# A change to a kernel

A Trainium2 kernel in raw Bass. Each change is traced through the code before it is run; then its result is given, and at the end why.

## The inputs

From the reference program:

~~~python
D_MODEL = 1024
BATCH = 1
SEQ = 256
DEPTH = 2
BRANCH_W = 512
N_BRANCH = 3
CONV_K = 3
POOL_WINDOWS = (2, 4, 8, 16)
N_POOL_GROUPS = 4
POOL_GROUP_W = BRANCH_W // N_POOL_GROUPS
N_HEADS = 8
N_KV_HEADS = 2
HEAD_DIM = 64
KV_W = N_KV_HEADS * HEAD_DIM
WINDOW = 128
BLOCK = 128
ROPE_THETA = 10000.0
NEG_INF = -1e30
D_FF = 3584
N_EXPERTS = 8
TOP_K = 2
D_FF_EXPERT = 1792
PLE_DIM = 256
EPS = 1e-6
OFF_CONV_C = BRANCH_W
OFF_CONV_U = 2 * BRANCH_W
OFF_POOL = 3 * BRANCH_W
OFF_Q = OFF_POOL + BRANCH_W
OFF_K = OFF_Q + N_HEADS * HEAD_DIM
OFF_V = OFF_K + KV_W
OFF_GATE = OFF_V + KV_W
D_IN = OFF_GATE + N_BRANCH * D_MODEL
kernel_name = 'hybrid_conv_pool_swa_moe_trunk'
_drawn_inputs = setup_inputs
def setup_inputs(seed: int = 0) -> dict:
    key = jax.random.key(seed)
    ks = jax.random.split(key, 24)
    def nrm(k, shape, scale):
        return jax.random.normal(k, shape, jnp.float32) * scale
    def gain(k, shape):
        return 1.0 + 0.01 * jax.random.normal(k, shape, jnp.float32)
    n_dense = (DEPTH + 1) // 2
    n_moe = DEPTH // 2
    return {
        'x': nrm(ks[0], (BATCH, SEQ, D_MODEL), 1.0),
        'p': nrm(ks[1], (DEPTH, BATCH, SEQ, PLE_DIM), 1.0),
        'positions': jnp.broadcast_to(jnp.arange(SEQ, dtype=jnp.int32), (BATCH, SEQ)),
        'norm_mix_g': gain(ks[2], (DEPTH, D_MODEL)),
        'w_in': nrm(ks[3], (DEPTH, D_MODEL, D_IN), D_MODEL ** -0.5),
        'conv_w': nrm(ks[4], (DEPTH, CONV_K, BRANCH_W), CONV_K ** -0.5),
        'pool_w': nrm(ks[5], (DEPTH, N_POOL_GROUPS, POOL_GROUP_W, POOL_GROUP_W), POOL_GROUP_W ** -0.5),
        'pool_scale': 1.0 + 0.1 * jax.random.normal(ks[6], (DEPTH, BRANCH_W), jnp.float32),
        'attn_sinks': nrm(ks[7], (DEPTH, N_HEADS), 1.0),
        'w_branch': nrm(ks[8], (DEPTH, N_BRANCH, BRANCH_W, D_MODEL), BRANCH_W ** -0.5),
        'w_out': nrm(ks[9], (DEPTH, D_MODEL, D_MODEL), D_MODEL ** -0.5),
        'norm_ffn_g': gain(ks[10], (DEPTH, D_MODEL)),
        'ffn_w_gu': nrm(ks[11], (n_dense, D_MODEL, 2 * D_FF), D_MODEL ** -0.5),
        'ffn_w_down': nrm(ks[12], (n_dense, D_FF, D_MODEL), D_FF ** -0.5),
        'moe_router': nrm(ks[13], (n_moe, D_MODEL, N_EXPERTS), D_MODEL ** -0.5),
        'moe_w_gu': nrm(ks[14], (n_moe, N_EXPERTS, D_MODEL, 2 * D_FF_EXPERT), D_MODEL ** -0.5),
        'moe_w_down': nrm(ks[15], (n_moe, N_EXPERTS, D_FF_EXPERT, D_MODEL), D_FF_EXPERT ** -0.5),
        'norm_ple_g': gain(ks[16], (DEPTH, D_MODEL)),
        'ple_w_proj': nrm(ks[17], (DEPTH, PLE_DIM, D_MODEL), PLE_DIM ** -0.5),
        'ple_w_gate': nrm(ks[18], (DEPTH, D_MODEL, D_MODEL), D_MODEL ** -0.5),
        'final_norm_g': gain(ks[19], (D_MODEL,)),
    }
def setup_inputs(seed=0):
    import zlib
    import numpy as np
    out = dict(_drawn_inputs(seed))
    spreads = {}
    factors = {'norm_mix_g': 2.716,
     'attn_sinks': 19.205,
     'norm_ffn_g': 13.046,
     'norm_ple_g': 200.0,
     'final_norm_g': 182.558,
     'p': 3.937,
     'ple_w_proj': 3.944,
     'ple_w_gate': 5.795}
    for name, (base, spread) in spreads.items():
        noise = np.random.default_rng([zlib.crc32(name.encode()), seed]).standard_normal(out[name].shape)
        drawn = base * np.exp(spread * noise) if base else spread * noise
        out[name] = __import__('jax').numpy.asarray(drawn.astype(out[name].dtype))
    for name, factor in factors.items():
        out[name] = (out[name] * factor).astype(out[name].dtype)
    return out
~~~

## The kernel

This version passes the check below. Parts that the changes do not touch are left out, as marked.

~~~python
from contextlib import ExitStack
import numpy as np
import concourse.bass as bass
from concourse import mybir
F32 = mybir.dt.float32
F32R = mybir.dt.float32r
I32 = mybir.dt.int32
U32 = mybir.dt.uint32
ALU = mybir.AluOpType
ACT = mybir.ActivationFunctionType
AX = mybir.AxisListType
P = 128
D = 1024
SEQ = 256
NB = SEQ // P
KD = D // P
# ... lines 17 to 19 left out
HEADS, KV_HEADS, HD = 8, 2, 64
HALF = HD // 2
D_FF = 3584
EXPERTS = 8
# ... lines 24 to 54 left out
NTH_Y = {0: 0, 1: 1, 3: 2, 4: 3, 6: 4}
# ... lines 56 to 58 left out
DENSE_F = D_FF // 512
DENSE_TILES = tuple(("gate" if j < 2 else "up", 0, j % 2) for j in range(4)) + tuple(
    (("gate", "up", "down")[j // 2], f - (j > 3), j % 2) for f in range(1, DENSE_F) for j in range(6)) + (
    ("down", DENSE_F - 1, 0), ("down", DENSE_F - 1, 1))
# ... lines 63 to 76 stand in the diff
AT_WEIGHTS = (6, 9, 12)
QUAD_STEPS = tuple((i, b, nh) for i, b in QUAD_ORDER for nh in range(2))
# ... lines 79 to 89 left out
def trunk(nc, x, p, positions, norm_mix_g, w_in, conv_w, pool_w, pool_scale, attn_sinks, w_branch,
# ... lines 91 to 93 left out
    with ctx:
        def sb(name, shape, dt=F32):
            return ctx.enter_context(nc.sbuf_tensor(name, shape, dt))
        def sem(name):
            return ctx.enter_context(nc.semaphore(name))
# ... lines 99 to 101 left out
        Y = sb("Y", [P, NB, D])
# ... lines 103 to 115 left out
        sg = sb("sg", [P, NB, 512])
        tmp = sb("tmp", [P, D])
# ... lines 118 to 126 left out
        ident = sb("ident", [P, P])
# ... lines 128 to 159 left out
        more_i = sb("more_i", [P, 1], I32)
# ... lines 161 to 170 stand in the diff
        pick = sb("pick", [P, 6, NB, 2])
# ... lines 172 to 180 stand in the diff
        p_sb = upool[:, 0:NB, 16:]
        first_g = logit_col[0:KD, 0:P]
        first_pT = sc[:, :].rearrange("p (k n) -> p k n", k=2)
        first_wp = raw[:, RAW - 1, :].rearrange("p (k n) -> p k n", k=2)
        c_sb = Y[:, 1, :].rearrange("p (c n) -> p c n", c=CH)
        pooled = sg[:, :, :].rearrange("p b n -> p (b n)").rearrange("p (c n) -> p c n", c=CH)
# ... lines 187 to 193 left out
        xe = br[:, 4:6, :].rearrange("p s (k n) -> p s k n", k=KD)
# ... lines 195 to 197 left out
        aT_tail = hTf[:, 3 * D:3 * D + 512].rearrange("p (s k n) -> p s k n", s=2, k=2)
# ... lines 199 to 206 stand in the diff
        hi_ready, lo_ready, tile_used = sem("hi_ready"), sem("lo_ready"), sem("tile_used")
# ... lines 208 to 220 left out
        ms_ready, rstd_ready, y_ready = sem("ms_ready"), sem("rstd_ready"), sem("y_ready")
# ... lines 222 to 239 left out
        gu_done, down_done = sem("gu_done"), sem("down_done")
        silu_ready = [sem(f"silu_ready{i}") for i in range(3)]
        act_ready = [sem(f"act_ready{i}") for i in range(3)]
# ... lines 243 to 254 stand in the diff
        lists_ready = [None] + [sem(f"lists_ready{i}") for i in (1, 2)]
        route_done = [None] + [sem(f"route_done{i}") for i in (1, 2)]
        slots_ready = [None] + [sem(f"slots_ready{i}") for i in (1, 2)]
        rows_landed = [None] + [sem(f"rows_landed{i}") for i in (1, 2)]
        gathered = [None] + [sem(f"gathered{i}") for i in (1, 2)]
        xe_hi = [None] + [sem(f"xe_hi{i}") for i in (1, 2)]
        xe_lo = [None] + [sem(f"xe_lo{i}") for i in (1, 2)]
# ... lines 262 to 287 left out
        def wait_product(eng, b, last, signal, n, t, i=0, per=0, stream=1):
# ... lines 289 to 297 left out
        def tokens(b):
            return slice(b * P, (b + 1) * P)
        def cols(nh):
            return slice(nh * 512, (nh + 1) * 512)
        def scores_of(u):
# ... lines 303 to 308 stand in the diff
            return ps[:, b0:b0 + 2, :]
# ... lines 310 to 315 left out
        def _(sp):
            def fetch(t, parts, i=0, per=0, stream=1):
                land, _, lo, _ = STREAMS[stream]
                if t >= RAW:
                    sp.wait_ge(lo, t - RAW + 1 + i * per)
                for dst, src in parts:
# ... lines 322 to 330 stand in the diff
                        c0 = f * 512 + (D_FF if kind == "up" else 0)
                        fetch(t, [(raw_slot(t, 512), rows(ffn_w_gu[0], 4 * part, 4, c0, 512))])
            def experts(stream, t0):
                with sp.Fori(0, EXPERTS) as e:
                    gu = moe_w_gu[0, bass.ds(e, 1)].rearrange("e k n -> (e k) n")
                    dn = moe_w_down[0, bass.ds(e, 1)].rearrange("e k n -> (e k) n")
# ... lines 337 to 349 left out
            def first_rows_of(k):
                sp.dma_start(first_wp[:, k, :], ple_w_proj[0, k * P:(k + 1) * P, :]).then_inc(wp_in[k], 16)
            sp.dma_start(p_sb, p[0, 0].rearrange("(b p) n -> p b n", p=P)).then_inc(p_in[0], 16)
            for k in range(2):
                first_rows_of(k)
                sp.dma_start(X[:, k, :], x[0, k * P:(k + 1) * P, :]).then_inc(x_in[k], 16)
            sp.dma_start(first_g, norm_mix_g[0].rearrange("(k p) -> k p", p=P)).then_inc(g_first, 16)
            for l in range(DEPTH):
                t = LAYER_T0[l]
                w = w_in[l]
                if l == 0:
                    for k in range(PIECES):
                        land = (first_in[k], 16) if k < PIECES - 1 else (landed[0], 32)
                        sp.dma_start(raw_slot(0, 512)[:, k, :], rows(w, k, 1, OFF_Q, 512)[:, 0, :]).then_inc(*land)
# ... lines 364 to 366 left out
                for j, c0 in enumerate(CHAN_COLS):
                    u = t + T_CHAN + j
                    if u == RAW - 1:
                        sp.wait_ge(proj_done, NB)
# ... lines 371 to 383 left out
                if l:
# ... lines 385 to 388 left out
                    sp.wait_ge(routed, 1)
                    more = sp.value_load(more_i[0:1, 0:1], min_val=0, max_val=1)
                    with sp.If(more > 0):
                        sp.wait_ge(lo_ready, u + 1)
                        for land in landed2:
                            sp.sem_inc(land, 32 * (BODY_TILES // RAW))
# ... lines 395 to 405 left out
        def _(pool):
# ... lines 407 to 444 left out
            def rms(n):
                for b in range(NB):
                    pool.wait_ge(ms_ready, 2 * (NB * n + b + 1))
                    if n == 0:
                        pool.tensor_scalar(rstd[:, b:b + 1], ms[:, b, 0:1], EPS, None, ALU.add).then_inc(ms_plus, 1)
# ... lines 450 to 455 left out
                if n == 0:
# ... lines 457 to 459 left out
                    for b in range(NB):
                        pool.wait_ge(proj_out, b + 1)
                        pool.dma_start(proj_rows[b * P:(b + 1) * P, :], spare[b]).then_inc(proj_kept, 16)
                    pool.wait_ge(y_ready, 2 * NB)
# ... lines 464 to 471 left out
                if n in NTH_Y and NTH_Y[n] + 1 < len(gains):
                    pool.wait_ge(y_ready, 2 * NB * (NTH_Y[n] + 1))
                    pool.dma_start(g_row[:, :], on_all(gains[NTH_Y[n] + 1])).then_inc(g_in, 16)
            done = [4]
            def chain(ins):
                done[0] += 1
                ins.then_inc(pool_step, 1)
                pool.wait_ge(pool_step, done[0])
            def pooling(l):
                pool.wait_ge(tables, 2)
                for g in range(CH):
# ... lines 483 to 486 left out
                    for k in range(g + 1):
                        dst = wsum[:, k % 2, :]
                        chain(pool.tensor_tensor(dst[:, 16:], src[:, 16:], src[:, 16 - w:16 - w + SEQ],
                                                 ALU.add))
# ... lines 491 to 493 left out
                    chain(pool.tensor_tensor(mean[:, 16:15 + w], src[:, 16:15 + w], rcount[:, 0:w - 1],
# ... lines 495 to 522 stand in the diff
                pool.wait_ge(ye_stored[s], 16 + i * 16)
                pool.sem_inc(rows_free[s], 1)
            def picks(s):
                for n, (b, k) in enumerate(((0, 0), (0, 1), (1, 0), (1, 1))):
# ... lines 527 to 530 left out
                    pool.indirect_dma_start(Y[:, n % 2, :], None, ye_rows[s][:, :], bass.IndirectOffsetOnAxis(
                        pick_row[:, s - 1, b, k:k + 1], 0)).then_inc(picks_in[n % 2], 16)
# ... lines 533 to 539 stand in the diff
                    pool.wait_ge(gathered[s], 2 + e * 2)
                    rows_of(s, e + 1)
# ... lines 542 to 544 left out
                if s == 1:
                    pool.wait_ge(gathered[1], 2 * EXPERTS)
                picks(s)
# ... lines 548 to 555 stand in the diff
                        pool.wait_ge(routed, 1)
                        more = pool.value_load(more_i[0:1, 0:1], min_val=0, max_val=1)
# ... lines 558 to 573 left out
        def _(act):
            def split_hi(t, i=0, per=0, stream=1):
# ... lines 576 to 580 left out
                act.activation(buffer(t, 0), raw[:, t % RAW, :], ACT.Copy).then_inc(hi, 1)
            def turn_hi(n, places=None):
                for at, (b, half) in enumerate(turn_order(n)):
# ... lines 584 to 590 left out
                    elif places is None or at in places:
                        act.wait_ge(turned, 4 * n + at + 1)
                        act.activation(hT[:, 0, 4 * half:4 * half + 4, b * P:(b + 1) * P],
                                       ps[:, turn_bank(n, b, half), :].rearrange("p (k n) -> p k n", k=4),
                                       ACT.Copy).then_inc(hT_hi, 1)
            def gate_rows_hi(piece):
# ... lines 597 to 600 left out
                ks = slice(2 * piece, 2 * piece + 2)
                act.activation(hT[:, 0, ks, tokens(0)],
                               ps[:, GATE_BANKS[piece], 0:256].rearrange(
                                   "p (k n) -> p k n", k=2), ACT.Copy).then_inc(hT_hi if piece else last_hi, 1)
            def last_rows_hi(piece):
# ... lines 606 to 609 left out
                ks = slice(4 + 2 * piece, 6 + 2 * piece)
                act.activation(hT[:, 0, ks, P:2 * P],
                               ps[:, LAST_BANKS[piece], 0:256].rearrange(
                                   "p (k n) -> p k n", k=2), ACT.Copy).then_inc(hT_hi if piece else last_hi, 1)
# ... lines 614 to 629 left out
            def mean_square(b, nh, ready, count, into=None):
                act.wait_ge(ready, count)
                act.activation(Y[:, b, cols(nh)] if into is None else into, X[:, b, cols(nh)], ACT.Square, scale=D ** -0.5,
                               accum_out=ms[:, b, nh:nh + 1]).then_inc(ms_ready, 1)
            def weight_exp():
                act.wait_ge(sel_ready, 3)
                act.wait_ge(rstd_ready, NB * 5)
                for b in range(NB):
# ... lines 638 to 643 stand in the diff
                               ).then_inc(proj_out, 1)
            def hold_proj(b):
                act.wait_ge(proj_done, b + 1)
                act.activation(halves(spare[b]), two_banks(FIRST_PROJ_BANKS[b]), ACT.Copy
                               ).then_inc(proj_out, 1)
            def p_hi(bank):
# ... lines 650 to 664 left out
            def dense(t0):
                for j in range(DENSE_N):
                    for f in range(DENSE_F):
# ... lines 668 to 675 stand in the diff
                    elif j + 2 == DENSE_N:
                        split_gate_hi(0, 0)
                    for f in range(DENSE_F):
                        if j == gate_tile(f) + 2:
# ... lines 680 to 691 stand in the diff
                    if j == AT_LAST:
                        act.wait_ge(used, t0 + j + i * BODY_TILES)
                        act.activation(sg[:, 0, 0:256], ps[:, 4, 0:256], ACT.Silu).then_inc(silu_ready[s], 1)
                        if not last:
                            gather_hi(s, 0, 2 + i * 2)
                    if j in AT_EVICT:
                        act.wait_ge(a_turned[s], AT_EVICT.index(j) + 1 + i * (LAST_F + 1))
# ... lines 699 to 704 left out
                    if j in AT_SILU:
                        act.wait_ge(used, t0 + j + i * BODY_TILES)
                        act.activation(sg[:, 0, :], ps[:, 4, :], ACT.Silu).then_inc(silu_ready[s], 1)
                    if j == AT_LAST:
                        act.wait_ge(a_turned[s], LAST_F + 1 + i * (LAST_F + 1))
                        act.activation(aT_tail[:, 0], ps[:, 7, 0:SEQ].rearrange("p (k n) -> p k n", k=2),
                                       ACT.Copy).then_inc(aT_hi[s], 1)
                        if not last:
                            gather_hi(s, 1, 2 + i * 2)
                    if last and s == 1 and j == AT_SILU[1]:
                        act.wait_ge(gT_turned, 1)
                        act.activation(GT[:, :], ps[:, 7, 0:SEQ], ACT.Copy).then_inc(gT_ready, 1)
                for nh in range(2):
# ... lines 718 to 721 left out
                    if last and s == 1:
                        act.activation(ye[:, 0, cols(nh)], ps[:, nh, :], ACT.Copy).then_inc(ye_hi, 1)
                    else:
                        act.wait_ge(rows_free[s], 1 + i)
                        act.activation(rows_out[:, cols(nh)], ps[:, nh, :], ACT.Copy).then_inc(down_free[s], 1)
            def experts(s, t0):
                if s == 2:
                    act.wait_ge(tile_used, LAYER_T0[1] + T_PLE[1])
                    act.sem_inc(hi_ready2, BODY_TILES)
# ... lines 731 to 738 stand in the diff
                else:
# ... lines 740 to 750 left out
            def first_norm(nh):
                act.wait_ge(rstd_ready, NB)
                act.wait_ge(y_ready, 2)
                act.activation(Y[:, 1, cols(nh)], X[:, 1, cols(nh)], ACT.Copy, scale=rstd[:, 1:2]
                               ).then_inc(y_ready, 1)
# ... lines 756 to 764 left out
            act.activation(g_mix_col[:, :], ps[:, 7, 0:KD], ACT.Copy).then_inc(g_taken, 1)
# ... lines 766 to 779 left out
            for l in range(DEPTH):
# ... lines 781 to 789 left out
                for b in range(NB):
                    wait_product(act, b, NB - 1, kv_done, l + 1, t0 + 2)
                    act.activation(v_sb[:, b, :], ps[:, 2 + b, P:2 * P], ACT.Copy).then_inc(v_ready, 1)
# ... lines 793 to 843 left out
                if l == 0:
                    act.wait_ge(router_lo, 1)
                    act.activation(router_split[:, :, 0], router_sb[:, :, :], ACT.Copy).then_inc(router_hi, 1)
# ... lines 847 to 854 left out
                if l == 0:
                    for nh in range(2):
                        mean_square(1, nh, x_out, nh + 3)
# ... lines 858 to 863 stand in the diff
                        last_rows_hi(piece)
# ... lines 865 to 899 left out
                for b in range(NB):
# ... lines 901 to 910 left out
                    if l:
                        act.wait_ge(y_ready, 2 * (NB * NTH_Y[6] + b) + 1)
# ... lines 913 to 921 left out
        def _(dve):
            done = [0]
            def chain(ins):
                done[0] += 1
                ins.then_inc(dve_step, 1)
                dve.wait_ge(dve_step, done[0])
# ... lines 928 to 962 left out
            def turn_lo(n, places=None):
                for at, (b, half) in enumerate(turn_order(n)):
# ... lines 965 to 973 left out
                    elif places is None or at in places:
                        dve.wait_ge(hT_hi, 4 * n + at + 1)
                        ks = slice(4 * half, 4 * half + 4)
# ... lines 977 to 980 left out
            def gate_rows_lo(piece):
# ... lines 982 to 985 left out
                ks = slice(2 * piece, 2 * piece + 2)
# ... lines 987 to 991 left out
            def last_rows_lo(piece):
# ... lines 993 to 996 left out
                ks = slice(4 + 2 * piece, 6 + 2 * piece)
# ... lines 998 to 1040 left out
            def values_lo(l, b):
                dve.wait_ge(att_hi, 2 * l + b + 1)
                dve.tensor_tensor(brv[:, 5, :, tokens(b)], ps[:, 2, :].rearrange("p (c n) -> p c n", c=CH),
                                  brv[:, 4, :, tokens(b)].bitcast(F32), ALU.subtract).then_inc(att_lo, 1)
# ... lines 1045 to 1076 left out
            def build_lists(s):
                for b in range(NB):
                    for k in range(2):
                        ins = dve.tensor_scalar(list_hot[:, 2 * b + k, :], slot_row[:, :], place2[:, s - 1, b, k:k + 1],
                                                None, ALU.is_equal)
# ... lines 1082 to 1116 stand in the diff
                        for b in range(NB):
                            for nh in range(2):
                                wait_half(dve, b, nh, down_done, 0, t0 + DENSE_N - 1)
# ... lines 1120 to 1126 left out
            def add_pick(s, n):
                b, k = n // 2, n % 2
                dve.wait_ge(picks_in[n % 2], 16 * (2 * (s - 1) + n // 2 + 1))
                dve.scalar_tensor_tensor(out=X[:, b, :], in0=Y[:, n % 2, :],
                                         scalar=pick_w[:, s - 1, b, k:k + 1], in1=X[:, b, :],
                                         op0=ALU.mult, op1=ALU.add).then_inc(picks_used, 1)
                dve.wait_ge(picks_used, 4 * (s - 1) + n + 1)
            def expert(s, t0, i, last):
                used = STREAMS[s][3]
# ... lines 1136 to 1143 stand in the diff
                        dve.wait_ge(used, t0 + j + i * BODY_TILES)
                        dve.tensor_tensor(tmp[:, 0:512], ps[:, 5, :], sg[:, 0, :], ALU.mult
                                          ).then_inc(act_ready[s], 1)
                    if j == AT_LAST:
                        dve.wait_ge(silu_ready[s], LAST_F + 1 + i * (LAST_F + 1))
                        dve.tensor_tensor(tmp[:, 0:256], ps[:, 4, 256:512], sg[:, 0, 0:256], ALU.mult
                                          ).then_inc(act_ready[s], 1)
                        if not last:
                            gather_lo(s, 0, 2 + i * 2)
                    if j in AT_EVICT:
                        dve.wait_ge(aT_hi[s], AT_EVICT.index(j) + 1 + i * (LAST_F + 1))
                        dve.tensor_tensor(aT_moe[:, 1], ps[:, 6, :].rearrange("p (k n) -> p k n", k=4),
                                          aT_moe[:, 0].bitcast(F32), ALU.subtract).then_inc(aT_lo[s], 1)
# ... lines 1157 to 1166 left out
                    if j == AT_LAST:
                        dve.wait_ge(aT_hi[s], LAST_F + 1 + i * (LAST_F + 1))
                        dve.tensor_tensor(aT_tail[:, 1], ps[:, 7, 0:SEQ].rearrange("p (k n) -> p k n", k=2),
                                          aT_tail[:, 0].bitcast(F32), ALU.subtract).then_inc(aT_lo[s], 1)
# ... lines 1171 to 1174 left out
                if last and s == 1:
                    over = dve.value_load(more_i[0:1, 0:1], min_val=0, max_val=1)
                    for nh in range(2):
                        dve.wait_ge(ye_hi, nh + 1)
                        dve.tensor_tensor(ye[:, 1, cols(nh)], ps[:, nh, :], ye[:, 0, cols(nh)].bitcast(F32),
                                          ALU.subtract).then_inc(ye_lo, 1)
                    return over
            def token_weights():
# ... lines 1183 to 1186 left out
                last = EXPERTS - 1
# ... lines 1188 to 1210 left out
            def experts(s, t0):
                if s == 2:
                    build_lists(2)
                    take_lists(2)
                    dve.sem_inc(lo_ready2, BODY_TILES)
# ... lines 1216 to 1222 stand in the diff
                    for e in range(EXPERTS - 1):
# ... lines 1224 to 1247 left out
            def take_off(period, bits, count):
                chain(dve.tensor_scalar(turns[:, 0], ang[:, 0], 1.0 / period, 12582912.0, ALU.mult, ALU.add))
                chain(dve.tensor_scalar(turns[:, 0], turns[:, 0], -12582912.0, None, ALU.add))
                for part in parts(period, bits, count):
                    chain(dve.scalar_tensor_tensor(out=ang[:, 0], in0=turns[:, 0], scalar=-part, in1=ang[:, 0],
                                                   op0=ALU.mult, op1=ALU.add))
            def piece_lo(k):
# ... lines 1255 to 1257 left out
                    dve.wait_ge(hi_ready, 1)
# ... lines 1259 to 1266 stand in the diff
                                  ).then_inc(y_ready, 1)
            dve.wait_ge(x_in[1], 16)
            dve.tensor_tensor_reduce(out=Y[:, 1, :], in0=X[:, 1, :], in1=X[:, 1, :], scale=1.0 / D, scalar=0.0,
                                     op0=ALU.mult, op1=ALU.add, accum_out=ms[:, 1, 0:1]).then_inc(ms_ready, 2)
# ... lines 1271 to 1525 left out
        def _(pe):
# ... lines 1527 to 1571 left out
            def att_scores(l, u):
# ... lines 1573 to 1578 left out
                for i in range(nh):
                    h = h0 + i
                    rows = slice(h % 2 * HD, (h % 2 + 1) * HD)
# ... lines 1582 to 1594 left out
            def att_values(l, u):
# ... lines 1596 to 1603 left out
                for i in range(8):
# ... lines 1605 to 1607 left out
                    rows = slice(h % 2 * HD, (h % 2 + 1) * HD)
# ... lines 1609 to 1631 left out
            def turn_dense(f):
                for b in range(NB):
                    pe.wait_ge(act_ready[0], NB * f + b + 1)
                    for k in range(4):
                        ins = pe.transpose(ps[:, 6 + b, k * P:(k + 1) * P],
                                           tmp[:, b * 512 + k * P:b * 512 + (k + 1) * P], ident[:, :])
                    ins.then_inc(a_turned[0], 1)
# ... lines 1639 to 1649 left out
            def dense(t0):
                first_gate(t0)
                for j, (kind, f, part) in enumerate(DENSE_TILES):
# ... lines 1653 to 1656 left out
                    if kind == "down" and f < DENSE_F - 1:
                        for b in range(NB):
                            if part == 0:
                                pe.wait_ge(aT_lo[0], NB * f + b + 1)
                            ins = down_part(t, f, part, b)
                        ins.then_inc(tile_used, 1)
                    elif kind == "down" and part:
                        for b in range(NB):
                            for i in range(2):
                                pe.wait_ge(aT_lo[0], NB * f + b + 1)
# ... lines 1667 to 1671 left out
                    elif kind != "down":
                        for b in range(NB):
# ... lines 1674 to 1680 stand in the diff
                                              part + k == 0, part == 1 and k == 3)
# ... lines 1682 to 1690 stand in the diff
                    for k in range(2):
# ... lines 1692 to 1697 stand in the diff
                    pe.wait_ge(y_ready, 2 * (NB * NTH_Y[4] + 1) + half + 1)
                    for k in range(4):
                        at = 4 * half + k
                        for b in range(NB):
                            ins = pe.matmul(ps[:, 6 + half, k * P:(k + 1) * P], Y[:, b, at * P:(at + 1) * P],
                                            G[:, b, :].bitcast(F32), start=b == 0, stop=b == NB - 1)
                    ins.then_inc(gathered[1], 1)
            def turn_act(s, f, i, last):
                pe.wait_ge(act_ready[s], f + 1 + i * (LAST_F + 1))
# ... lines 1707 to 1711 left out
                ins.then_inc(a_turned[s], 1)
            def expert(s, t0, i, last):
                _, _, lo, used = STREAMS[s]
                for j, (kind, f, part) in enumerate(EXPERT_TILES):
                    t = t0 + j
                    pe.wait_ge(lo, t + 1 + i * BODY_TILES)
                    if kind == "down":
                        if part == 0:
                            pe.wait_ge(aT_lo[s], f + 1 + i * (LAST_F + 1))
# ... lines 1721 to 1733 left out
                    else:
                        if f == 0 and kind == "gate":
                            pe.wait_ge(xe_lo[s], part + 1 + i * 2)
                        if f and part == 0 and kind != "up":
                            pe.wait_ge(silu_ready[s], f + i * (LAST_F + 1))
                        for k in range(4):
                            for m, (sl, sr) in enumerate(((0, 0), (0, 1), (1, 0))):
                                ins = pe.matmul(ps[:, 5 if kind == "up" else 4, :], xe[:, sl, 4 * part + k, :],
                                                slot(t, sr, 512)[:, k, :], start=part + k + m == 0,
                                                stop=part == 1 and k == 3 and m == 2)
                    ins.then_inc(used, 1)
                    if j == AT_ROUTE and last and s == 1:
                        pe.wait_ge(g_ready, 2)
                        for b in range(NB):
                            ins = pe.transpose(ps[:, 7, tokens(b)], G[:, b, :].bitcast(F32), ident[:, :])
# ... lines 1749 to 1754 stand in the diff
                                    start=k == 0, stop=k == 1)
# ... lines 1756 to 1786 left out
            def logit_rows(b):
                pe.wait_ge(route_step, b + 1)
                pe.matmul(ps[:, LOGIT_BANKS[b], P:P + EXPERTS], logit_col[:, tokens(b)], halves_sum[:, :],
                          start=True, stop=True).then_inc(logit_done, 1)
# ... lines 1791 to 1796 stand in the diff
                expert(s, t0, EXPERTS - 1, True)
# ... lines 1798 to 1835 left out
            pe.transpose(ps[:, 7, 0:KD], first_g, ident[0:KD, 0:KD]).then_inc(p_turned, 1)
# ... lines 1837 to 2030 left out
~~~

## The check

Each version is built for the chip and then run in the instruction-level simulator with its race detector on. The run must end, and the outputs must be finite and agree with the reference within bounds. A version can fail by a data race, a semaphore race, a deadlock, NaN or inf, wrong values, a read of memory that it has not written, or a refusal by the build. The simulator fills memory that was never written with NaN and refuses most reads of bytes that still belong to an earlier tile. The race detector takes semaphore waits and drains, with what follows from them, as order. Queue order serves between TensorE's matmuls and transposes, except in the row-tile case below; on another engine it does not order a compute instruction's write after an earlier compute instruction's read, whatever the distance. It also counts as data races, when nothing orders them, two engines on one PSUM bank and 32-partition quadrant, reads included; two matmuls from different row tiles of one tiling mode into one bank and quadrant; and two Pool instructions in which different Q7 cores both read or both write the same 16 partitions, the cores being counted from each operand's start partition. A wait on an engine's compute instruction covers its earlier compute instructions. Most reads of SBUF or PSUM bytes last written under another tensor's name are refused, padding included.

## Change 1, to the kernel above

~~~diff
--- before.py
+++ after.py
@@ -63,14 +63,16 @@
 DENSE_N = len(DENSE_TILES)
 def gate_tile(f):
     return 6 * f - 2 if f else 0
+def act_tile(f):
+    return gate_tile(f) + 4
 def turn_tile(f):
-    return gate_tile(f + 1) if f < DENSE_F - 1 else DENSE_N - 4
+    return gate_tile(f + 1) + 2 if f < DENSE_F - 1 else DENSE_N - 4
 LAST_F = 3
 EXPERT_TILES = (("gate", 0, 0), ("gate", 0, 1), ("up", 0, 0), ("up", 0, 1),
                 ("gate", 1, 0), ("gate", 1, 1), ("up", 1, 0), ("up", 1, 1), ("down", 0, 0), ("down", 0, 1),
                 ("gate", 2, 0), ("gate", 2, 1), ("up", 2, 0), ("up", 2, 1), ("down", 1, 0), ("down", 1, 1),
                 ("both", 3, 0), ("both", 3, 1), ("down", 2, 0), ("down", 2, 1), ("down", 3, 0))
-AT_ROUTE, AT_TURN, AT_NEXT = 3, (4, 10, 16, 18), 10
+AT_ROUTE, AT_TURN, AT_NEXT = 3, (4, 10, 16, 18), 16
 AT_SILU, AT_MUL, AT_EVICT = (2, 6, 12), (4, 8, 14), (5, 11, 17)
 AT_LAST = 18
 AT_COMBINE = (8, 9, 13, 14)
@@ -161,10 +163,7 @@
         G = sb("G", [P, NB, P], F32R)
         GT = sb("GT", [P, SEQ], F32R)
         tok_f = sb("tok_f", [P, NB])
-        slot_first = sb("slot_first", [P, EXPERTS])
-        slot_part = sb("slot_part", [P, 4, EXPERTS])
-        slot_row4 = sb("slot_row4", [P, 4, EXPERTS], U32)
-        quarter = sb("quarter", [P, 1])
+        slot_tok = sb("slot_tok", [P, EXPERTS], U32)
         nth = sb("nth", [P, NB, 2, EXPERTS])
         tok_hot = sb("tok_hot", [P, NB, 2, EXPERTS], F32R)
         place2 = sb("place2", [P, 2, NB, 2])
@@ -172,9 +171,8 @@
         pick_row = sb("pick_row", [P, 2, NB, 2], U32)
         pick_w = sb("pick_w", [P, 2, NB, 2])
         proj_rows = nc.dram_tensor("proj_rows", [SEQ, D], F32, kind="Internal").ap()
+        act_rows = nc.dram_tensor("act_rows", [SEQ, 512], F32, kind="Internal").ap()
         y_rows = nc.dram_tensor("y_rows", [SEQ, D], F32, kind="Internal").ap()
-        list_rows = nc.dram_tensor("list_rows", [P, EXPERTS], F32, kind="Internal").ap()
-        y_parts = y_rows.rearrange("t (a c) -> (t a) c", a=4)
         ye_rows = [None, nc.dram_tensor("ye_rows1", [(EXPERTS - 1) * P, D], F32, kind="Internal").ap(),
                    nc.dram_tensor("ye_rows2", [EXPERTS * P, D], F32, kind="Internal").ap()]
         q_rot = Y[:, 0, :].rearrange("p (b n) -> p b n", b=NB)
@@ -199,8 +197,8 @@
         rows_in, rows_out = Y[:, 0, :], Y[:, 1, :]
         brf = br[:, :, :].rearrange("p r n -> p (r n)")
         spare = [qT[:, :, :].rearrange("p c n -> p (c n)"), kT[:, :, :].rearrange("p h n -> p (h n)")]
-        rows_turned = spare[0].rearrange("p (k n) -> p k n", k=KD)
-        y_part = [rows.rearrange("p (a c) -> p a c", a=4) for rows in spare]
+        act_part = spare[0].rearrange("p (b t c) -> p b t c", b=NB, t=4)
+        act_turned = spare[1].rearrange("p (b k n) -> p b k n", b=NB, k=4)
         aT_dense = brf[:, 0:4096].rearrange("p (u s k n) -> p u s k n", u=2, s=2, k=4)
         ps = ctx.enter_context(nc.psum_tensor("ps", [P, 8, 512], F32))
         landed = [sem(f"landed{i}") for i in range(RAW)]
@@ -243,12 +241,12 @@
         a_turned = [sem(f"a_turned{i}") for i in range(3)]
         aT_hi = [sem(f"aT_hi{i}") for i in range(3)]
         aT_lo = [sem(f"aT_lo{i}") for i in range(3)]
+        act_moved = sem("act_moved")
         x_ffn = sem("x_ffn")
         x_moe, x_more = sem("x_moe"), sem("x_more")
         logit_done, route_step, sel_ready, rank_done = (
             sem("logit_done"), sem("route_step"), sem("sel_ready"), sem("rank_done"))
         router_hi, router_lo = sem("router_hi"), sem("router_lo")
-        lists_moved = sem("lists_moved")
         last_turned, last_hi, last_lo = sem("last_turned"), sem("last_hi"), sem("last_lo")
         routed, y_stored = sem("routed"), sem("y_stored")
         g_ready = sem("g_ready")
@@ -303,6 +301,8 @@
             return Y[:, u % 2, :]
         def probs_of(half):
             return prT[:, :, :] if half == 0 else sc[:, :].rearrange("p (c n) -> p c n", c=4)
+        def turned_act(f, b):
+            return act_turned[:, b] if f < DENSE_F - 1 else ps[:, 6 + b, :].rearrange("p (k n) -> p k n", k=4)
         def halves(a):
             return a.rearrange("p (h n) -> p h n", h=2)
         def two_banks(b0):
@@ -322,9 +322,26 @@
                     sp.dma_start(dst, src).then_inc(land[t % RAW], 32 // len(parts))
             def rows(w, k0, nk, c0, n):
                 return w[k0 * P:(k0 + nk) * P, c0:c0 + n].rearrange("(k p) n -> p k n", p=P)
+            def store_act(f):
+                for b in range(NB):
+                    sp.wait_ge(act_ready[0], NB * f + b + 1)
+                    sp.dma_start(act_rows[b * P:(b + 1) * P, :], tmp[:, cols(b)]).then_inc(act_moved, 16)
+            def fetch_act(f):
+                sp.wait_ge(act_moved, 160 * f + 16 * NB)
+                if f:
+                    sp.wait_ge(a_turned[0], NB * f)
+                for b in range(NB):
+                    for a in range(4):
+                        sp.dma_start(act_part[a * 32:(a + 1) * 32, b], act_rows[b * P:(b + 1) * P, a * P:(a + 1) * P]
+                                     .rearrange("(t i) c -> i t c", t=4)).then_inc(act_moved, 16)
             def dense(t0):
                 for j, (kind, f, part) in enumerate(DENSE_TILES):
                     t = t0 + j
+                    for n in range(DENSE_F - 1):
+                        if j == act_tile(n) + 8:
+                            store_act(n)
+                        if j == act_tile(n) + 9:
+                            fetch_act(n)
                     if kind == "down":
                         fetch(t, [(raw_slot(t, D), rows(ffn_w_down[0], 4 * f + 2 * part, 2, 0, D))])
                     else:
@@ -495,28 +512,10 @@
                                              ALU.mult))
                     pool.tensor_tensor(pooled[:, g, :], mean[:, 16:], upool[:, g, 16:], ALU.subtract
                                        ).then_inc(pooled_ready, 1)
-            def store_parts(b):
-                pool.wait_ge(y_ready, 2 * (NB * NTH_Y[4] + b) + 2)
-                for a in range(4):
-                    ins = pool.tensor_copy(y_part[b][:, a].rearrange("p (k j) -> p k j", k=KD),
-                                           Y[:, b, :].rearrange("p (k a j) -> p k a j", k=KD, a=4)[:, :, a])
-                chain(ins)
-                pool.dma_start(y_rows[b * P:(b + 1) * P, :], spare[b]
-                               ).then_inc(y_stored, 16)
             def rows_of(s, i):
-                for part in range(4):
-                    pool.indirect_dma_start(rows_in[:, part * 256:(part + 1) * 256], None, y_parts[:, :],
-                                            bass.IndirectOffsetOnAxis(slot_row4[:, part, i:i + 1], 0)
-                                            ).then_inc(rows_landed[s], 16)
-            def move_lists(s):
-                pool.wait_ge(slots_ready[s], 1)
-                pool.dma_start(list_rows[:, :], slot_first[:, :]).then_inc(lists_moved, 16)
-                pool.wait_ge(lists_moved, 80 * (s - 1) + 16)
-                for a in range(4):
-                    pool.dma_start(slot_part[a * 32:(a + 1) * 32, :, :],
-                                   list_rows.rearrange("(t i) e -> i t e", t=4)).then_inc(lists_moved, 16)
-                pool.wait_ge(lists_moved, 80 * s)
-                chain(pool.tensor_scalar(slot_row4[:, :, :], slot_part[:, :, :], quarter[:, 0:1], None, ALU.add))
+                pool.indirect_dma_start(rows_in, None, y_rows[:, :],
+                                        bass.IndirectOffsetOnAxis(slot_tok[:, i:i + 1], 0)
+                                        ).then_inc(rows_landed[s], 16)
             def store_rows(s, i):
                 pool.wait_ge(down_free[s], 3 + i * 2)
                 pool.dma_start(ye_rows[s][i * P:(i + 1) * P, :], rows_out).then_inc(ye_stored[s], 16)
@@ -533,7 +532,7 @@
             def experts(s):
                 pool.sem_inc(down_free[s], 1)
                 pool.sem_inc(rows_free[s], 1)
-                move_lists(s)
+                pool.wait_ge(slots_ready[s], 1)
                 if s == 2:
                     rows_of(s, 0)
                 for e in range(EXPERTS - 1):
@@ -548,8 +547,6 @@
             for l in range(DEPTH):
                 for n in range(3):
                     if l and n == 2:
-                        for b in range(NB):
-                            store_parts(b)
                         pool.wait_ge(y_stored, 16 * NB)
                         pool.wait_ge(turned, 28)
                         experts(1)
@@ -638,6 +635,9 @@
                     ins = act.activation(wts[:, b, 1:2], wts[:, b, 0:1], ACT.Exp, scale=rstd[:, b:b + 1])
                 ins.then_inc(route_step, 1)
                 act.activation(nmx[:, 0, 0:1], power[:, :], ACT.Silu)
+            def store_y(b):
+                act.wait_ge(y_ready, 2 * (NB * NTH_Y[4] + b + 1))
+                act.dma_start(y_rows[b * P:(b + 1) * P, :], Y[:, b, :]).then_inc(y_stored, 16)
             def proj_out_of(b):
                 wait_half(act, b, 1, proj_done, NB, LAYER_T0[1] + T_PROJ)
                 act.activation(halves(M[:, b, :]), two_banks(PROJ_BANKS[b]), ACT.Copy
@@ -668,8 +668,7 @@
                         if j == turn_tile(f) + 1:
                             for b in range(NB):
                                 act.wait_ge(a_turned[0], NB * f + b + 1)
-                                act.activation(aT_dense[:, f % 2, 0, :, tokens(b)],
-                                               ps[:, 6 + b, :].rearrange("p (k n) -> p k n", k=4), ACT.Copy
+                                act.activation(aT_dense[:, f % 2, 0, :, tokens(b)], turned_act(f, b), ACT.Copy
                                                ).then_inc(aT_hi[0], 1)
                     if j + 2 < DENSE_N:
                         split_hi(t0 + j + 2)
@@ -680,12 +679,11 @@
                             for b in range(NB):
                                 wait_product(act, b, NB - 1, gu_done, f + 1, t0 + gate_tile(f) + 1)
                                 act.activation(sg[:, b, :], ps[:, 4 + b, :], ACT.Silu).then_inc(silu_ready[0], 1)
-            def gather_hi(s, half, n, bank=None):
+            def gather_hi(s, half, n, bank=2):
                 act.wait_ge(gathered[s], n + half + 1)
-                ks = slice(4 * half, 4 * half + 4)
-                rows = (rows_turned[:, ks, :] if bank is None else
-                        ps[:, bank + half, :].rearrange("p (k n) -> p k n", k=4))
-                act.activation(xe[:, 0, ks, :], rows, ACT.Copy).then_inc(xe_hi[s], 1)
+                act.activation(xe[:, 0, 4 * half:4 * half + 4, :],
+                               ps[:, bank + half, :].rearrange("p (k n) -> p k n", k=4), ACT.Copy
+                               ).then_inc(xe_hi[s], 1)
             def expert(s, t0, i, last):
                 used = STREAMS[s][3]
                 for j in range(BODY_TILES):
@@ -731,8 +729,9 @@
                     for t in range(2):
                         split_hi(BODY_TILES + t, stream=2)
                 for half in range(2):
-                    gather_hi(s, half, 0, 6 if s == 1 else None)
+                    gather_hi(s, half, 0, 6 if s == 1 else 2)
                 if s == 1:
+                    store_y(1)
                     proj_out_of(1)
                     for e in range(EXPERTS - 1):
                         expert(s, t0, e, False)
@@ -858,6 +857,7 @@
                     turn_hi(2, (2, 3))
                     dense(t0 + T_FFN[0])
                 else:
+                    store_y(0)
                     mean_square(1, 0, x_out, 7)
                     turn_hi(6, (2,))
                     for piece in range(2):
@@ -1082,35 +1082,40 @@
                 ins.then_inc(lists_ready[s], 1)
             def take_lists(s):
                 dve.wait_ge(route_done[s], 1)
-                dve.tensor_scalar(slot_first[:, :], ps[:, 4, SEQ:SEQ + EXPERTS], 4.0, None, ALU.mult
-                                  ).then_inc(slots_ready[s], 1)
-            def turn_rows(s, n):
-                dve.wait_ge(rows_landed[s], 64 * n)
-                for part in range(4):
-                    ins = dve.transpose(rows_turned[:, :, part * 32:(part + 1) * 32],
-                                        rows_in[:, part * 256:(part + 1) * 256].rearrange("p (k j) -> p k j", k=KD))
-                ins.then_inc(gathered[s], 2)
-            def gather_lo(s, half, n, bank=None):
+                dve.tensor_copy(slot_tok[:, :], ps[:, 4, SEQ:SEQ + EXPERTS]).then_inc(slots_ready[s], 1)
+            def gather_lo(s, half, n, bank=2):
                 dve.wait_ge(xe_hi[s], n + half + 1)
                 ks = slice(4 * half, 4 * half + 4)
-                rows = (rows_turned[:, ks, :] if bank is None else
-                        ps[:, bank + half, :].rearrange("p (k n) -> p k n", k=4))
-                dve.tensor_tensor(xe[:, 1, ks, :], rows, xe[:, 0, ks, :].bitcast(F32), ALU.subtract
-                                  ).then_inc(xe_lo[s], 1)
+                dve.tensor_tensor(xe[:, 1, ks, :], ps[:, bank + half, :].rearrange("p (k n) -> p k n", k=4),
+                                  xe[:, 0, ks, :].bitcast(F32), ALU.subtract).then_inc(xe_lo[s], 1)
             def dense(t0):
                 for j in range(DENSE_N):
                     for f in range(DENSE_F):
                         if j == gate_tile(f) + 4:
                             dve.wait_ge(tile_used, t0 + j)
+                            if f:
+                                dve.wait_ge(act_moved, 160 * f)
                             for b in range(NB):
                                 dve.wait_ge(silu_ready[0], NB * f + b + 1)
-                                dve.tensor_tensor(tmp[:, cols(b)], ps[:, 6 + b, :], sg[:, b, :], ALU.mult
-                                                  ).then_inc(act_ready[0], 1)
+                                last = f == DENSE_F - 1
+                                names = "p (k a j) -> p k a j"
+                                dve.tensor_tensor(
+                                    tmp[:, cols(b)] if last else tmp[:, cols(b)].rearrange(
+                                        "p (a k j) -> p k a j", a=4, k=4),
+                                    ps[:, 6 + b, :] if last else ps[:, 6 + b, :].rearrange(names, k=4, a=4),
+                                    sg[:, b, :] if last else sg[:, b, :].rearrange(names, k=4, a=4), ALU.mult
+                                    ).then_inc(act_ready[0], 1)
+                        if j == turn_tile(f) and f < DENSE_F - 1:
+                            dve.wait_ge(act_moved, 160 * (f + 1))
+                            for b in range(NB):
+                                for part in range(4):
+                                    ins = dve.transpose(act_turned[:, b, :, part * 32:(part + 1) * 32],
+                                                        act_part[:, b, part].rearrange("p (k j) -> p k j", k=4))
+                                ins.then_inc(a_turned[0], 1)
                         if j == turn_tile(f) + 1:
                             for b in range(NB):
                                 dve.wait_ge(aT_hi[0], NB * f + b + 1)
-                                dve.tensor_tensor(aT_dense[:, f % 2, 1, :, tokens(b)],
-                                                  ps[:, 6 + b, :].rearrange("p (k n) -> p k n", k=4),
+                                dve.tensor_tensor(aT_dense[:, f % 2, 1, :, tokens(b)], turned_act(f, b),
                                                   aT_dense[:, f % 2, 0, :, tokens(b)].bitcast(F32), ALU.subtract
                                                   ).then_inc(aT_lo[0], 1)
                     if j == DENSE_N - 1:
@@ -1136,8 +1141,6 @@
                 for j in range(BODY_TILES):
                     if last and s == 1 and j == 1:
                         build_g()
-                    if j == AT_NEXT and not last:
-                        turn_rows(s, s + i)
                     if j in AT_MUL:
                         f = AT_MUL.index(j)
                         dve.wait_ge(silu_ready[s], f + 1 + i * (LAST_F + 1))
@@ -1216,7 +1219,6 @@
                     for t in range(2):
                         split_lo(BODY_TILES + t, stream=2)
                 if s == 2:
-                    turn_rows(s, 1)
                     for half in range(2):
                         gather_lo(s, half, 0)
                 if s == 1:
@@ -1259,8 +1261,6 @@
                 cs = slice(k * 512, (k + 1) * 512)
                 dve.tensor_tensor(split[:, 0, 1, cs], raw[:, 0, cs], split[:, 0, 0, cs].bitcast(F32),
                                   ALU.subtract).then_inc(first_lo if k < PIECES - 1 else lo_ready, 1)
-            for a in range(4):
-                dve.memset(quarter[a * 32:(a + 1) * 32, :], float(a))
             dve.wait_ge(rstd_ready, 1)
             for nh in range(2):
                 dve.tensor_scalar(Y[:, 0, cols(nh)], X[:, 0, cols(nh)], rstd[:, 0:1], None, ALU.mult
@@ -1674,7 +1674,7 @@
                             if part == 0 and kind == "gate":
                                 pe.wait_ge(silu_ready[0], NB * (f - 1) + b + 1)
                             if part == 0 and kind == "up" and f:
-                                pe.wait_ge(aT_lo[0], NB * (f - 1) + b + 1)
+                                pe.wait_ge(act_ready[0], NB * (f - 1) + b + 1)
                             for k in range(4):
                                 ins = product(ps[:, (4 if kind == "gate" else 6) + b, :],
                                               pair(hT, 4 * part + k, tokens(b)), tile_pair(t, 512, k, slice(0, 512)),
@@ -1682,9 +1682,8 @@
                             if kind == "gate" and part and b == 0:
                                 ins.then_inc(gu_done, 1)
                         ins.then_inc(tile_used, 1)
-                    for n in range(DENSE_F):
-                        if j == turn_tile(n):
-                            turn_dense(n)
+                    if j == turn_tile(DENSE_F - 1):
+                        turn_dense(DENSE_F - 1)
             def lists(s):
                 pe.wait_ge(lists_ready[s], 1)
                 for b in range(NB):
@@ -1692,6 +1691,13 @@
                         ins = pe.matmul(ps[:, 4, SEQ:SEQ + EXPERTS], list_hot[:, 2 * b + k, :], tok_hot[:, b, k, :],
                                         start=b + k == 0, stop=b + k == NB)
                 ins.then_inc(route_done[s], 1)
+            def turn_rows(s, n):
+                pe.wait_ge(rows_landed[s], n)
+                for k in range(KD):
+                    ins = pe.transpose(ps[:, 2 + k // 4, k % 4 * P:(k % 4 + 1) * P],
+                                       rows_in[:, k * P:(k + 1) * P], ident[:, :])
+                    if k % 4 == 3:
+                        ins.then_inc(gathered[s], 1)
             def first_rows():
                 pe.wait_ge(g_ready, 1)
                 for half in range(2):
@@ -1749,6 +1755,8 @@
                         ins.then_inc(gT_turned, 1)
                     if j in AT_TURN:
                         turn_act(s, AT_TURN.index(j), i, last)
+                    if j == AT_NEXT and not last:
+                        turn_rows(s, 16 * s + i * 16)
             def scatter(b, nh):
                 for k in range(2):
                     ins = pe.matmul(ps[:, SCATTER_BANKS[b] + nh, :], GT[:, tokens(b)], ye[:, k, cols(nh)],
@@ -1791,6 +1799,8 @@
             def experts(s, t0):
                 if s == 2:
                     lists(2)
+                if s == 2:
+                    turn_rows(s, 16)
                 with pe.Fori(0, EXPERTS - 1) as e:
                     expert(s, t0, e, False)
                 over = pe.value_load(more_i[0:1, 0:1], min_val=0, max_val=1) if s == 1 else None
~~~

### Trace

1. Hunks in order.
- Constants: `act_tile(f)` is new, `turn_tile(f)` moves two tiles later for f < 6, `AT_NEXT` goes from 10 to 16.
- Buffers: the `slot_*` quarter tables give way to `slot_tok`; `act_rows` is added in DRAM; `act_part` lies on `spare[0]` and `act_turned` on `spare[1]`; semaphore `act_moved` is added and `lists_moved` removed.
- SP: `store_act`, `fetch_act` and their calls at `act_tile(n) + 8` and `+ 9`.
- Pool: `store_parts` and `move_lists` go; `rows_of` becomes one indirect DMA.
- ACT: evictions read `turned_act`; `gather_hi` reads banks 2/3; `store_y` is added.
- DVE: the product writes `tmp` permuted, waits on `act_moved` and does 32x32 transposes; `turn_rows` goes.
- PE: `up` waits on `act_ready` in place of `aT_lo`; `turn_dense` runs only for f = 6; `turn_rows` transposes into banks 2/3.

2. Tile numbers. `gate_tile` is 0, 4, 10, 16, 22, 28, 34. `act_tile` is 4, 8, 14, 20, 26, 32, 38. The new `turn_tile` is 6, 12, 18, 24, 30, 36, 38; the old one was 4, 10, ..., 34, 38. `DENSE_N` is 4 + 36 + 2 = 42. `BODY_TILES` is 21. `32 * (BODY_TILES // RAW)` needs RAW to divide 21, and tile 2 is the kv tile, so the `u == RAW - 1` test over channel tiles rules out 3: RAW = 7. Static buffers inside a `Fori` body of 21 tiles likewise point to three split buffers.

3. Does the DRAM round trip deadlock? DVE at j = 6 waits `act_moved` 160. SP reaches `fetch_act(0)` at j = 13 after fetching tile 12, which needs lo >= t0 + 6. The split two tiles ahead (`split_hi(t0 + j + 2)`, and its lo partner by the same scheme) gives t0 + 8 before j = 6. For f = 5, SP needs lo >= t0 + 34 for tile 40, and before j = 36 there are t0 + 38. `act_tile(5) + 9` = 41 < 42, so the last fetch is issued. No cycle.

4. `act_moved` counts. `store_act` adds 32 and `fetch_act` adds 8 * 16 = 128, so 160 per f. Store f waits `act_ready` 2f + 1, raised after DVE waited `act_moved` 160f, so only store f can meet 160f + 32. This closes. `tmp` is rewritten only after 160f, when store f - 1 has finished.

5. Are `act_part` and `act_turned` reused safely? The fetch waits `a_turned` 2f, covering the transposes that read `act_part`. DVE reads `act_turned` for f - 1 at j = `gate_tile(f) + 3`, then multiplies at `+ 4`; store f waits for that product, fetch f waits for store f, and the next transpose waits 160(f + 1). This orders DVE's write after its own read. ACT's read is covered by `aT_hi`.

6. Layout. `tmp` block a, index (k, j) holds column 128k + 32a + j. The DMA puts token 32t + i on partition 32a + i. The 32x32 transpose then gives partition 32a + j, column 32t + i, which is the transposed activation. `a_turned` gets 12 increments from DVE and two from PE; PE's follow `act_ready` 13 and 14, after DVE's. Values and counts hold.

7. PSUM banks 6/7. `up` f waits `act_ready` 2(f - 1) + b + 1, and the product is now their last reader for f < 6. `turn_dense(6)` waits `act_ready` 13 and 14 before rewriting them. Closed.

8. `sg`. ACT writes `sg[:, b, :]` in `if j == gate_tile(f) + 2`; DVE reads it in the product of f at j = `gate_tile(f) + 4`. Does anything order the Silu of f after the product of f - 1? In the old code ACT evicted f - 1 at j = `gate_tile(f) + 1`, waiting `a_turned`, which followed `act_ready`. That wait now stands at j = `gate_tile(f) + 3`, after the Silu at `+ 2`.

9. Other orders, f = 2: PE's gate tile 10 waits for its lo split, made at DVE j = 8, where the product of f = 1 also stands earlier in the loop body. The Silu at j = 12 waits for gate tile 11 by `wait_product(act, b, NB - 1, gu_done, f + 1, ...)`, so it follows the product. The same spacing holds for f = 3 to 6, as `gate_tile(f) - 2 == act_tile(f - 1)`.

10. f = 1: `gate_tile(1)` = 4 and `act_tile(0)` = 4, so the spacing is 0. Lo splits of tiles 4 and 5 are made at DVE j = 2 and 3, before the product of f = 0 at j = 4. PE's gate tiles 4 and 5 wait `silu_ready[0]` 1 and 2 and their lo splits, not `act_ready`; only `up` at tile 6 waits on it. ACT at j = 4, 5 and 6 splits tiles 6, 7 and 8; with three buffers tile 8 needs tile 5 used. At j = 6 the Silu waits `gu_done` 2 or tile 5's use.
SP has no tie either: tile 8's fetch needs lo >= t0 + 2, and `store_act(0)` comes at SP j = 12. ACT's first wait that follows `act_ready` is `a_turned` at j = 7. So ACT's write of `sg[:, 0, :]` and `sg[:, 1, :]` for f = 1 is unordered with DVE's read of them for f = 0. The bodies of `split_hi` and `wait_product` are left out; their uses show landed tiles, buffer release and product completion, none of which implies the product of f = 0.

11. MoE. `turn_rows(s, 16 * s + i * 16)` waits 16 for s = 1, i = 0, and 32 for s = 2, i = 0 after two gathers; both match one DMA of 16 each. `gathered` rises by 2 per expert, matching Pool's `2 + e * 2`. Banks 2/3 are not used by gate, up, down or the activation turns in the printed body. `xe` is rewritten at `AT_LAST` = 18 after `used` t0 + 18, past the `both` tiles 16 and 17. PE waits `xe_lo` before the next body, so banks 2/3 are read out before their rewrite.

12. `store_y` reads `Y`; Pool waits `y_stored` 32 before it gathers into `Y[:, 0, :]` and before `rows_free` opens `Y[:, 1, :]`. An ACT-issued DMA in F32 with no cast is legal: the Trainium skill's DMA page ties only cast and accumulate to GpSimd. The 32x32 transposes are SBUF to SBUF, within what its VectorE page allows.

13. Weighing. Counts, layout, progress and the MoE path close. The fault is the moved `a_turned` wait: for f = 1, the Silu write of `sg` has no order against the product of f = 0. It is met in layer 0's dense part, before any MoE code, and a detector that takes only waits as order would report it even where timing is kind. Forecast: a data race on `sg` between ACT and DVE. The remaining doubt is in the unseen helper waits.

Verdict before the run: it fails with a data race (chance of passing: 14 in 100).

### Result

The version failed with a data race.

~~~text
RaceCondition: Single-core race (core 0)
WRITE(sg) without proper synchronization with prior op READ(sg) which is DVE instruction #225, but this WRITE is only synchronized with DVE instructions through #224.
Prior Instruction I-3387 : DVE TensorTensor wait:S[silu_ready0]>=1 out=[dt.float32@tmp_set:[[1024, 128], [32, 4], [128, 4], [1, 32]]] in=[dt.float32@ps_set+3072:[[4096, 128], [1, 512]], dt.float32@sg_set:[[1024, 128], [1, 512]]] op=AluOpType.mult  update:S[act_ready0]++1
Current Instruction I-1461 : ACT Activation wait:S[gu_done]>=2 out=[dt.float32@sg_set:[[1024, 128], [1, 512]]] in=[dt.float32@ps_set+2048:[[4096, 128], [1, 512]], 0, 1, 0] func=ActivationFunctionType.Silu  update:S[silu_ready0]++1
~~~

## Trying a fix

Step 10 already found this fault. ACT's Silu waiting `gu_done` 2 is the write for f = 1 (I-1461); DVE's product waiting `silu_ready0` 1 is the read for f = 0, b = 0 (I-3387, DVE #225). DVE is synchronized only through #224.

~~~diff
--- before.py
+++ after.py
@@ -679,4 +679,6 @@
                             for b in range(NB):
                                 wait_product(act, b, NB - 1, gu_done, f + 1, t0 + gate_tile(f) + 1)
+                                if f:
+                                    act.wait_ge(act_ready[0], NB * (f - 1) + b + 1)
                                 act.activation(sg[:, b, :], ps[:, 4 + b, :], ACT.Silu).then_inc(silu_ready[0], 1)
             def gather_hi(s, half, n, bank=2):
~~~

Each Silu after f = 0 now follows the product that last read its half of `sg`; counts 1 and 2 serve f = 1. DVE issues that product at j = 4, and it needs only the Silu of f = 0 and tiles before 4, so ACT waiting at j = 6 closes no cycle. No increment is added. The remaining risk is a second fault in the later MoE path, chiefly the moved `Y` stores and banks 2/3, where left-out waits matter. Chance of passing: 76 in 100.

The patched version passed the check.

The run confirms that the added wait removes the reported race and that no deadlock or second fault in the MoE path follows in the simulator on the paths that this run executed; the patched version was not run on a chip. The patch cures the fault and keeps the whole change. In the message it is ACT's write that is synchronized with DVE only through #224. Each f = 1 Silu can no longer overlap the f = 0 product that reads the same half of `sg`; for the b = 0 Silu the other half is not tied. For f = 2 to 6 step 9 found that order already standing, so by that reading the wait adds none there. That reading rests on left-out lines for where the lo splits stand, and the run does not test it, since the patch waits there too.

## Why change 1 failed

The rule, from the check's text and the message: a write on one engine must be ordered after the earlier read of the same bytes on another, by waits or drains and what follows from them. Before the change, the eviction's `a_turned` wait at j = `gate_tile(1) + 1` = 5 protected `sg`, since PE raised it only after `act_ready[0]`, and it stood ahead of the Silu at j = 6. A second path led through PE: `turn_dense(0)` stood at PE's j = 4 and waited `act_ready[0]` 1 and 2 before gate tile 5, whose `gu_done` 2 the Silu waits for. The change took away both, by moving the eviction and by dropping `turn_dense` for f < 6.

On a chip the order is equally missing. The Trainium skill's architecture page calls engines independent and unsynced access to the same memory a real hazard: a late product would multiply with the next Silu. Whether it does depends on timing.

The trace in hindsight. Steps 8 and 10 decided it, and they hold. Step 13 is incomplete where it says that the fault is the moved `a_turned` wait: had `turn_dense(0)` stayed at PE's j = 4, `gu_done` would still have carried the order, so the dropped PE wait is part of the cause. Step 10's doubt about the hidden bodies of `split_hi` and `wait_product` is settled by the message: nothing in them ordered this write after this read. Step 2's RAW = 7 and three split buffers were inferred from left-out lines, and step 10 uses the three buffers where tile 8 needs tile 5 used. The patched version keeps the DRAM round trip, its counts and the MoE path, and it passed, which agrees with steps 3 to 7, 11 and 12 in the simulator.

To carry over. When an eviction or turn is moved or removed in a software-pipelined loop, list what its waits also ordered, on that engine and through its signals on others, here the reuse of `sg`, and recount the first trip separately, since its tile spacing can differ from the later ones.
